# A change to a kernel

A Trainium2 kernel in Tile. Each change is traced through the code before it is run; then its result is given, and at the end why.

## The inputs

From the reference program:

~~~python
D_MODEL = 1024
BATCH = 1
SEQ = 512
DEPTH = 1
FOX_HEADS = 8
FOX_HEAD_DIM = 64
FOX_WIDTH = FOX_HEADS * FOX_HEAD_DIM
DIFF_HEADS = 4
DIFF_QK_DIM = 64
DIFF_V_DIM = 2 * DIFF_QK_DIM
DIFF_WIDTH = DIFF_HEADS * DIFF_V_DIM
BRANCH_WIDTH = 512
N_BRANCHES = 2
BLOCK_Q = 128
ROPE_THETA = 10000.0
NORM_EPS = 1e-6
SUBLN_EPS = 1e-5
SPLIT_SIZES = [
    FOX_WIDTH,
    FOX_WIDTH,
    FOX_WIDTH,
    FOX_HEADS,
    FOX_WIDTH,
    DIFF_HEADS * 2 * DIFF_QK_DIM,
    DIFF_HEADS * 2 * DIFF_QK_DIM,
    DIFF_WIDTH,
    DIFF_WIDTH,
    N_BRANCHES * D_MODEL,
]
N_IN = sum(SPLIT_SIZES)
SPLIT_POINTS = [int(v) for v in np.cumsum(SPLIT_SIZES)[:-1]]
MEM_LEN = 256
A_HEADS = 8
A_HEAD_DIM = 64
A_WIDTH = A_HEADS * A_HEAD_DIM
MOBA_BLOCK = 256
MOBA_TOPK = 3
Q_BLOCK = 128
G_HEADS = 4
G_WIDTH = D_MODEL - A_WIDTH
G_HEAD_V = G_WIDTH // G_HEADS
G_KEY_WIDTH = G_WIDTH // 2
G_HEAD_K = G_KEY_WIDTH // G_HEADS
G_GATE_RANK = 16
G_GATE_NORM = 16.0
G_CHUNK = 64
X_HEADS = 4
def setup_inputs(seed=0):
    out = dict(first_inputs(seed))
    for name, value in second_inputs(seed + 1).items():
        if name != "x":
            out[name + "_2"] = value
    return out
def setup_inputs(seed=0):
    import zlib
    import numpy as np
    out = dict(_drawn_inputs(seed))
    spreads = {}
    factors = {'b_gate_2': 3.925,
     'g_norm_2': 4.151,
     'norm_xattn_2': 8.0,
     'norm_mem_2': 8.0,
     'norm_mlp_2': 6.568}
    for name, (base, spread) in spreads.items():
        noise = np.random.default_rng([zlib.crc32(name.encode()), seed]).standard_normal(out[name].shape)
        drawn = base * np.exp(spread * noise) if base else spread * noise
        out[name] = __import__('jax').numpy.asarray(drawn.astype(out[name].dtype))
    for name, factor in factors.items():
        out[name] = (out[name] * factor).astype(out[name].dtype)
    return out
~~~

## The kernel

This version passes the check below. Parts that the changes do not touch are left out, as marked.

~~~python
import math
from contextlib import ExitStack
import numpy as np
import concourse.bass as bass
import concourse.tile as tile
from concourse import mybir
from concourse._compat import with_exitstack
from concourse.masks import make_identity
F32 = mybir.dt.float32
F32R = mybir.dt.float32r
U8 = mybir.dt.uint8
AF = mybir.ActivationFunctionType
ALU = mybir.AluOpType
PSUM = bass.MemoryType.PSUM
DRAM = bass.MemoryType.DRAM
P = 128
T = 512
D = 1024
NT = T // P
BIG = 1e30
HUGE = 3e38
LEVELS = (64, 32, 16, 8, 4, 2, 1)
NWIN = 640
IDLE = []
class Event:
    def __init__(self):
        self.at = None
class Weave:
    def __init__(self, tc):
        self.tc, self.nc = tc, tc.nc
        self.now, self.last = 0.0, None
        self.streams = []
    def _chain(self, cost):
        ins = self.nc.cur_bb.bb.instructions[-1]
        if self.last is not None:
            self.tc.add_manual_dep(ins, self.last, mybir.DependencyInfo(
                mybir.DependencyClass.NoSync, mybir.DependencyReason.DATA), reason="order")
        self.last = ins.name
        self.now += cost
    def mm(self, o, lhsT, rhs, start, stop):
        self.nc.tensor.matmul(o, lhsT, rhs, start=start, stop=stop)
        n, m = o.free_size(), o.partition_size()
        if rhs.dtype == F32R:
            self._chain(max(n * 0.4219, 107 if m > 64 else 53))
        else:
            self._chain(4 * max(n * 0.4219, 53))
    def mm3(self, o, lh, ll, rh, rl, start, stop):
        self.mm(o, lh, rh, start, False)
        self.mm(o, lh, rl, False, False)
        self.mm(o, ll, rh, False, stop)
    def transpose(self, o, i, ident):
        self.nc.tensor.transpose(o, i, ident)
        self._chain(109)
    def add(self, gen, first=False):
        item = [gen, 0.0, None]
        self.streams.insert(0, item) if first else self.streams.append(item)
    def run(self):
        while self.streams:
            soonest = None
            for item in list(self.streams):
                gen, at, ev = item
                if ev is not None:
                    if ev.at is None:
                        continue
                    at = ev.at
                if at <= self.now:
                    try:
                        y = next(gen)
                        item[1], item[2] = (0.0, y) if isinstance(y, Event) else (self.now + (y or 0.0), None)
                    except StopIteration:
                        self.streams.remove(item)
                    break
                soonest = at if soonest is None else min(soonest, at)
            else:
                assert soonest is not None, "streams wait for each other"
                assert self.now < 4e6
                IDLE.append((self.now, soonest - self.now))
                self.now = soonest
@with_exitstack
def two_block_kernel(ctx: ExitStack, tc: tile.TileContext, a: dict, out: bass.AP):
    nc = tc.nc
    x_in = a["x"][0]
    w_in, w_branch, w_out = a["w_in"][0], a["w_branch"][0], a["w_out"][0]
    w_in2, w_out2 = a["w_in_2"][0], a["w_out_2"][0]
    w_xq, w_xkv, w_xo = a["w_xq_2"][0], a["w_xkv_2"][0], a["w_xo_2"][0]
    w_up, w_down = a["w_up_2"][0], a["w_down_2"][0]
    const = ctx.enter_context(tc.tile_pool(name="const", bufs=1))
    wts = ctx.enter_context(tc.tile_pool(name="wts", bufs=4))
    big = ctx.enter_context(tc.tile_pool(name="big", bufs=1))
    small = ctx.enter_context(tc.tile_pool(name="small", bufs=8))
    dram = ctx.enter_context(tc.tile_pool(name="dram", bufs=1, space=DRAM))
    pe = Weave(tc)
    psum = ctx.enter_context(tc.tile_pool(name="psum", bufs=1, space=PSUM))
    free_at, taken = [0.0] * 8, {}
    def bank():
        i = min((z for z in range(8) if z not in taken.values()), key=lambda z: free_at[z])
        z = psum.tile([P, 512], F32, tag=f"b{i}", name=f"b{i}")
        taken[z.name] = i
        return z
    def put(z, lat=1500.0):
        free_at[taken.pop(z.name)] = pe.now + lat
    ident = const.tile([P, P], F32, name="ident")
    make_identity(nc, ident)
    ones = const.tile([P, P], F32R, name="ones")
    nc.vector.memset(ones.bitcast(F32), 1.0 / P)
    mhalf = const.tile([P, 1], F32, name="mhalf")
    nc.vector.memset(mhalf, -0.5)
    events = {}
    def ev(name):
        return events.setdefault(name, Event())
    def done(name, after=0.0):
        ev(name).at = pe.now + after
    def split(h, l, src, scale=None):
        hf = h.bitcast(F32)
        if scale is None:
            nc.scalar.copy(h, src)
            nc.vector.tensor_tensor(l, src, hf, op=ALU.subtract)
        else:
            nc.scalar.activation(h, src, AF.Copy, scale=scale)
            nc.vector.scalar_tensor_tensor(l, src, scale, hf, op0=ALU.mult, op1=ALU.subtract)
    def pair(pool, shape, tag, bufs=1):
        h = pool.tile(shape, F32R, tag=tag + "_h", name=tag + "_h", bufs=bufs)
        l = pool.tile(shape, F32R, tag=tag + "_l", name=tag + "_l", bufs=bufs)
        return h, l
    queue, loaded, early = [], [], []
    AHEAD = 2
    LATE2 = 4
    H2LAT, H2GAP = 9000.0, 1300.0
    TG = 6
    WAKE = 40
    LATE, LCUT = 3, 2
    LAT1, LATO, LATP = 5000.0, 5000.0, 5000.0
    def fetch(pool, src, bufs):
        c = src.shape[1]
        raw = pool.tile([P, src.shape[0] // P * c], F32, tag="raw", name="raw", bufs=bufs)
        nc.sync.dma_start(raw.rearrange("p (k c) -> p k c", c=c), src.rearrange("(k p) c -> p k c", p=P))
        return raw
    def load_w(src):
        k, c = src.shape[0] // P, src.shape[1]
        raw = early.pop(0) if early else fetch(wts, src, 2)
        wh = wts.tile([P, k * c], F32R, tag="wh", name="wh")
        wl = wts.tile([P, k * c], F32R, tag="wl", name="wl")
        split(wh, wl, raw)
        loaded.append(tuple(z.rearrange("p (k c) -> p k c", c=c) for z in (wh, wl)))
    def ahead(n):
        while len(loaded) < n and queue:
            load_w(queue.pop(0))
    def next_w(extra=AHEAD):
        ahead(1 + extra)
        return loaded.pop(0)
    class ProjT:
        def __init__(self, srcT, src, evac, need=(), name=None, lat=None, n=T):
            self.srcT, self.evac, self.need, self.name, self.lat, self.n = srcT, evac, need, name, lat or LATP, n
            self.kts = src.shape[0] // P
            cw = 1024 // self.kts
            self.blocks = [src[:, c:c + cw] for c in range(0, src.shape[1], cw)]
            self.cw = cw
            queue.extend(self.blocks)
        def part(self, acc, w, c, lo, hi):
            (xh, xl), (wh, wl) = self.srcT, w
            for k in range(self.kts):
                pe.mm3(acc[:, lo:hi], wh[:, k, c], wl[:, k, c], xh[:, k, lo:hi], xl[:, k, lo:hi],
                       k == 0, k == self.kts - 1)
                yield 0
        def run(self):
            for e in self.need:
                yield ev(e)
            m = 0
            for _ in self.blocks:
                w = next_w()
                for j in range(self.cw // P):
                    acc = bank()
                    yield from self.part(acc, w, slice(j * P, j * P + P), 0, self.n)
                    self.evac(m, acc[:, :self.n])
                    put(acc)
                    if self.name:
                        done(self.name if len(self.blocks) * self.cw == P else f"{self.name}{m}", self.lat)
                    m += 1
    class LateT:
        def __init__(self, jobs, first, last, cut):
            self.jobs, self.events, self.cut, self.held = jobs, (first, last), cut, []
        def first(self):
            for e in self.events[0]:
                yield ev(e)
            for i, j in enumerate(self.jobs):
                w, acc = next_w(min(AHEAD, len(self.jobs) - 1 - i)), bank()
                self.held.append((j, w, acc))
                yield from j.part(acc, w, slice(0, P), 0, self.cut)
        def rest(self):
            for e in self.events[1]:
                yield ev(e)
            for i, (j, w, acc) in enumerate(self.held):
                yield from j.part(acc, w, slice(0, P), self.cut, T)
                ahead(min(AHEAD, i + 1))
                j.evac(0, acc)
                put(acc)
                if j.name:
                    done(j.name, j.lat)
    class ProjN:
        def __init__(self, srcT, src, evac, need=(), tiles=None, name=None, nt=NT, depth=2, cut=0, knead=None,
                     kts=None, lat=2500.0):
            self.srcT, self.evac, self.need, self.tiles = srcT, evac, need, tiles
            self.name, self.nt, self.lat, self.cut, self.knead = name, nt, lat, cut, knead or {}
            self.n = src.shape[0] // (2 * P)
            self.flat = self.n - depth
            self.kts = kts or range(0, 2 * self.n, 2)
            queue.extend(src[k * P:(k + 2) * P, :] for k in self.kts)
        def go(self, i, k, t):
            s = slice(t * P, t * P + P)
            (xh, xl), (wh, wl) = self.srcT, self.ws[i]
            pe.mm3(self.accs[t], xh[:, self.kts[i] + k, s], xl[:, self.kts[i] + k, s], wh[:, k, :], wl[:, k, :],
                   i == 0 and k == 0, i == self.n - 1 and k == 1)
        def rows(self, lo, hi):
            for i in range(lo, min(hi, self.flat)):
                if i in self.knead:
                    yield ev(self.knead[i])
                self.ws.append(next_w())
                for k in range(2):
                    for t in range(self.nt):
                        self.go(i, k, t)
                        yield 0
        def first(self):
            for e in self.need:
                yield ev(e)
            self.accs = [bank() for _ in range(self.nt)]
            self.ws = []
            yield from self.rows(0, self.cut)
# ... lines 228 to 247 left out
        def run(self):
            yield from self.first()
            yield from self.rest()
    class Do:
        def __init__(self, f):
            self.run = f
    def stream(jobs):
        for j in jobs:
            yield from j.run()
    def sumsq(src, junk):
        ss = small.tile([P, 1], F32, tag="ss", name="ss", bufs=12)
        nc.scalar.activation(junk, src, AF.Square, scale=1.0 / 32, accum_out=ss)
        return ss
    def plus_eps(ss):
        nc.gpsimd.tensor_scalar(ss, ss, 1e-6, None, op0=ALU.add)
        return ss
    def rstd_of(parts):
        ms = parts[-1]
        if len(parts) == 1:
            plus_eps(ms)
        else:
            nc.gpsimd.tensor_tensor(ms, ms, parts[0], op=ALU.add)
        rs = small.tile([P, 1], F32, tag="rs", name="rs")
        nc.gpsimd.tensor_tensor(rs, ms, mhalf, op=ALU.pow)
        return rs
    def gain(pool, ap, bufs=2):
        g = pool.tile([P, D], F32, tag="gain", name="gain", bufs=bufs)
        nc.scalar.dma_start(g, ap.to_broadcast([P, D]))
        return g
    def norm_t(pool, src, g, dst, t, name, lat, gap=1700.0, parts=None, hot=True):
        xn = pool.tile([P, D], F32, tag="xn", name="xn", bufs=2)
# ... lines 279 to 294 left out
    class Att:
        def __init__(self, pool, wk_bufs, p_bufs, zg_bufs):
            self.pool, self.wk_bufs, self.p_bufs, self.zg_bufs = pool, wk_bufs, p_bufs, zg_bufs
            self.ptt = pair(pool, [P, 2560], "pt")
            self.free = [0, 1]
        def pts(self, j, i, nj=1, step=1, istep=0, w=P):
            return [bass.AP(z.tensor, z.offset + 384 * j + P * i, [list(z.ap[0]), [384 * step + P * istep, nj], [1, w]])
                    for z in self.ptt]
        def row(self, j, b):
            o = 2048 - 384 * j if b else 512 * j
            return [z[:, o:o + T - P * j] for z in self.ptt]
        def wk(self, name="wk", dtype=F32):
            return self.pool.tile([P, T], dtype, tag="wk", name=name, bufs=self.wk_bufs)
        def two(self, tag, dtype=F32R):
            return self.pool.tile([P, 2, T], dtype, tag=tag, name=tag, bufs=2)
        def stack_q(self, src, scale):
            q = self.two("q2")
            for c in range(2):
                own, other = slice(64 * c, 64 * c + 64), slice(64 - 64 * c, 128 - 64 * c)
                split(q[own, c, :], q[other, c, :], src[own, :], scale)
            return q
        def stack_k(self, src):
            k, l = self.two("k2"), self.pool.tile([P, T], F32R, tag="kl", name="kl", bufs=2)
            for c in range(2):
                own, other = slice(64 * c, 64 * c + 64), slice(64 - 64 * c, 128 - 64 * c)
                split(k[own, c, :], l[own, :], src[own, :])
                nc.gpsimd.tensor_copy(k[other, c, :], k[own, c, :])
            return k, l
        def o(self, tag="o", bufs=2):
            return self.pool.tile([P, T], F32, tag=tag, name=tag, bufs=bufs)
        def gate(self, z):
            th = self.wk("th")
            nc.scalar.activation(th, z, AF.Tanh, scale=0.5)
            zg = self.pool.tile([P, T], F32, tag="zg", name="zg", bufs=self.zg_bufs)
            nc.vector.scalar_tensor_tensor(zg, th, 1.0, z, op0=ALU.add, op1=ALU.mult)
            return zg
        def probs(self, s, n, window):
            p = self.pool.tile([P, T], F32, tag="p", name="p", bufs=self.p_bufs)
            m = small.tile([P, 1], F32, tag="m", name="m")
            nc.vector.tensor_tensor_reduce(out=p[:, :n], in0=s[:, :n], in1=window, scale=1.0, scalar=HUGE,
                                           op0=ALU.add, op1=ALU.min, accum_out=m)
            put(s)
            sm = small.tile([P, 1], F32, tag="sm", name="sm")
            nc.scalar.activation(p[:, :n], p[:, :n], AF.Exp, bias=m, scale=-1.0, accum_out=sm)
            r = small.tile([P, 1], F32, tag="r", name="r")
            nc.vector.reciprocal(r, sm)
            return p, r
        def transposed(self, p, i, b):
            tp = bank()
            for j in range(i + 1):
                k = i - j if b else j
                pe.transpose(tp[:, k * P:k * P + P], p[:, j * P:j * P + P], ident)
            if b:
                pts = [bass.AP(z.tensor, z.offset + 2048 - 384 * i, [list(z.ap[0]), [512, i + 1], [1, P]])
                       for z in self.ptt]
            else:
                pts = self.pts(0, i, i + 1)
            split(*pts, tp[:, :(i + 1) * P].rearrange("p (j s) -> p j s", s=P))
            put(tp)
        def scores(self, q, k, c, i):
            n = (i + 1) * P
            s = bank()
            qs, own = slice(i * P, i * P + P), slice(64 * c, 64 * c + 64)
            pe.mm(s[:, :n], q[:, c, qs], k[0][:, c, :n], True, False)
            pe.mm(s[:, :n], q[own, c, qs], k[1][own, :n], False, True)
            return s, n
# ... lines 361 to 377 left out
        def values128(self, v, h, b):
            av = bank()
            for j in range(NT):
                c = slice(j * P, T)
                e = slice(h * P, h * P + P)
                pe.mm3(av[:, c], v[0][:, j, e], v[1][:, j, e], *self.row(j, b), j == 0, j == NT - 1)
            self.free.append(b)
            o = self.o()
            nc.scalar.copy(o, av)
            put(av)
            return o
        def log_sigmoid(self, zs, shape):
            nas = [self.wk("na")[:shape[0], :shape[1]] for _ in zs]
            for z, na in zip(zs, nas):
                nc.vector.scalar_tensor_tensor(na, z, -1.0, z, op0=ALU.mult, op1=ALU.min)
                nc.scalar.activation(na, na, AF.Exp)
            for na in nas:
                nc.scalar.activation(na, na, AF.Ln, bias=1.0)
            for z, na in zip(zs, nas):
                nc.vector.scalar_tensor_tensor(z, z, 0.0, na, op0=ALU.min, op1=ALU.subtract)
# ... lines 398 to 418 left out
        def q_evac(self, store, scale):
            return lambda n, acc: store.append(self.stack_q(acc, scale))
        def k_evac(self, store):
            return lambda n, acc: store.append(self.stack_k(acc))
    def attention(free, units, ahead_of, behind):
        lat1 = lambda u: LAT1 + 4.0 * u["n"]
        pend, nxt, out, b = [], 0, None, None
        def finish():
            o, at, b, _ = out
            yield max(0.0, at - pe.now)
            for e in o.get("vneed", ()):
                yield ev(e)
            yield from o["out"](b) or ()
        for i, u in enumerate(units):
            while nxt < len(units) and nxt <= i + ahead_of:
                w = units[nxt]
                if nxt > i and any(ev(e).at is None or ev(e).at > pe.now for e in w["need"]):
                    break
                for e in w["need"]:
                    yield ev(e)
                with tc.high_priority():
                    pend.append((w["scores"](), pe.now + lat1(w)))
                nxt += 1
                yield 0
            if out is not None and (i - out[3] > behind or "out" in u):
                yield from finish()
                out = None
                yield 0
            st, at = pend.pop(0)
            yield max(0.0, at - pe.now)
            if b is None:
                while not [z for z in free if z or "keep0" not in u or ev(u["keep0"]).at]:
                    yield 300.0
                b = max(free) if "keep0" in u else free[0]
                free.remove(b)
            with tc.high_priority():
                u["turn"](st, b)
            if "out" in u:
                out, b = (u, pe.now + LATO, b, i), None
            yield 0
        yield from finish()
    def v64_evac(v):
        def f(t, acc):
            vv = v[t].rearrange("p (h c) -> p h c", c=P)
            split(vv[:, :, :64], vv[:, :, 64:], acc.rearrange("p (h c) -> p h c", c=64))
        return f
    def v128_evac(v):
        return lambda t, acc: split(v[0][:, t, :], v[1][:, t, :], acc)
    rows = dram.tile([8, P, NWIN], F32, name="rows")
    crow = dram.tile([8, T], F32, name="crow")
    x1 = dram.tile([T, D], F32, name="x1")
    hT = pair(big, [P, 8, T], "hT")
    mixT = pair(big, [P, 8, T], "mixT")
    def cols(base, t, n=1):
        return w_in[:, base + P * t:base + P * (t + n)]
    def cols2(base, t, n=1):
        return w_in2[:, base + P * t:base + P * (t + n)]
    def sub(z, k0, n):
        return z[0][:, k0:k0 + n, :], z[1][:, k0:k0 + n, :]
    vps = ctx.enter_context(ExitStack())
    vpool = vps.enter_context(tc.tile_pool(name="vpool", bufs=1))
    v3 = sub(mixT, 0, 4)
    tgs = ctx.enter_context(ExitStack())
    tgp = tgs.enter_context(tc.tile_pool(name="tgp", bufs=1))
    with tc.tile_pool(name="n1", bufs=2) as n1:
        xts = []
        vb = ProjN(hT, w_in[:, 3080:3592], v128_evac(v3), tiles=[f"h1_{t}" for t in range(NT)], name="vb", depth=4)
        for t in range(NT):
            xt = n1.tile([P, D], F32, tag="xt", name="xt", bufs=4)
            nc.sync.dma_start(xt, x_in[t * P:t * P + P, :])
            xts.append(xt)
            if t == 0:
                g = gain(n1, a["g_pre"])
            early.append(fetch(n1, queue[t], NT))
        warm = n1.tile([P, 1], F32, name="warm")
        nc.scalar.activation(warm, mhalf, AF.Square)
        wake = bank()
        for i in range(WAKE):
            pe.transpose(wake[:, i % 4 * P:i % 4 * P + P], ident, ident)
        put(wake)
        def first_norms():
            for t in range(NT):
                yield from norm_t(n1, xts[t], g, hT, t, "h1_", lat=6000.0 if t == 0 else 1000.0, gap=1200.0)
        pe.add(first_norms())
        pe.add(stream([vb]))
        pe.run()
    vt = vpool.tile([P, NT, 1024], F32R, tag="v", name="v")
    v4 = [vt[:, t, :] for t in range(NT)]
    with tc.tile_pool(name="a1", bufs=1) as a1:
        att = Att(a1, 3, 4, 4)
        win = a1.tile([P, T], F32, name="win")
        nc.gpsimd.memset(win, 0.0)
        nc.gpsimd.affine_select(win, win, pattern=[[-1, T]], compare_op=ALU.is_ge, fill=BIG,
                                base=T - P, channel_multiplier=1)
        wf = a1.tile([P, 8, 8], F32, name="wf")
        nc.scalar.dma_start(wf, w_in[:, 1536:1544].rearrange("(k p) c -> p k c", p=P))
        wfh, wfl = pair(a1, [P, 8, 8], "wfs")
        split(wfh, wfl, wf)
        bf = a1.tile([8, 1], F32, name="bf")
        nc.scalar.dma_start(bf, a["b_forget"].rearrange("o h -> h o"))
        def forget():
            fs = bank()
            for k in range(8):
                pe.mm3(fs[:8, :], wfh[:, k, :], wfl[:, k, :], hT[0][:, k, :], hT[1][:, k, :], k == 0, k == 7)
                yield 0
            cs = att.wk("cs")[:8, :]
            nc.vector.tensor_scalar(cs, fs[:8, :], bf, None, op0=ALU.add)
            put(fs)
            att.log_sigmoid([cs], (8, T))
            one8 = att.wk("one8")[:8, :]
            nc.vector.memset(one8, 1.0)
            c8 = att.wk("c8")[:8, :]
            nc.vector.tensor_tensor_scan(c8, one8, cs, 0.0, op0=ALU.mult, op1=ALU.add)
            nc.gpsimd.dma_start(crow, c8)
            done("crow", 9000.0)
        rc = a1.tile([P, T], F32, tag="wn", name="rc", bufs=2)
        nc.scalar.dma_start(rc, a["c_cos"])
        rsn = a1.tile([P, T], F32, tag="wn", name="rsn", bufs=2)
        nc.scalar.dma_start(rsn, a["c_sin"])
        lv = []
        for nm in ("lambda_q1", "lambda_k1", "lambda_q2", "lambda_k2"):
            lt = att.wk(nm)[:, :64]
            nc.scalar.dma_start(lt, a[nm].to_broadcast([P, 64]))
            lv.append(lt)
        les = []
        for i in range(2):
            ld = a1.tile([P, 1], F32, name=f"ld{i}")
            nc.vector.scalar_tensor_tensor(lv[2 * i], lv[2 * i], 1.0, lv[2 * i + 1], op0=ALU.mult, op1=ALU.mult,
                                           accum_out=ld)
            nc.scalar.activation(ld, ld, AF.Exp)
            les.append(ld)
        lam = a1.tile([P, 1], F32, name="lam")
        nc.vector.tensor_tensor(lam, les[0], les[1], op=ALU.subtract)
        lam_init = 0.8 - 0.6 * math.exp(-0.3 * 0)
        nc.vector.tensor_scalar(lam, lam, lam_init, None, op0=ALU.add)
        gs = a1.tile([P, 1], F32, name="gs")
        nc.scalar.dma_start(gs, a["g_subln"].rearrange("o e -> e o"))
        nc.vector.tensor_scalar(gs, gs, 0.5 * (1.0 - lam_init), None, op0=ALU.mult)
        eps5 = a1.tile([P, 1], F32, name="eps5")
        nc.vector.memset(eps5, 1e-5)
        def rope_evac(store, scale=None):
            def f(n, acc):
                raw, sw = att.wk("raw"), att.wk("sw")
                nc.scalar.copy(raw, acc)
                for b in range(4):
                    nc.sync.dma_start(sw[32 * b:32 * b + 32], raw[32 * (b ^ 1):32 * (b ^ 1) + 32])
                nc.vector.tensor_tensor(raw, raw, rc, op=ALU.mult)
                nc.gpsimd.tensor_tensor(sw, sw, rsn, op=ALU.mult)
                nc.vector.tensor_tensor(raw, raw, sw, op=ALU.add)
                store.append(att.stack_q(raw, scale) if scale else att.stack_k(raw))
            return f
        def bias_rows():
            tab = a1.tile([32, 8], F32, name="tab")
            nc.scalar.dma_start(tab, a["rp_table_2"])
            th, tl = pair(a1, [32, 8], "tabs")
            split(th, tl, tab)
            yield ev("dk0")
            for c, n in ((slice(0, 512), 2), (slice(512, NWIN), 8)):
                w = c.stop - c.start
                raw = att.wk("hot")[:32, :w]
                nc.scalar.dma_start(raw, a["c_hot"][:, c])
                hot = att.wk("hotr", F32R)[:32, :w]
                nc.scalar.copy(hot, raw)
                far = tgp.tile([P, T], F32, tag="tg", name="far", bufs=TG)[:8, :w]
                nc.scalar.dma_start(far, a["c_far"][:, c])
                yield 12000.0
                s = bank()
                pe.mm(s[:8, :w], th, hot, True, False)
                pe.mm(s[:8, :w], tl, hot, False, True)
                nc.vector.tensor_tensor(far, s[:8, :w], far, op=ALU.add)
                put(s)
                for h in range(0, 8, n):
                    nc.gpsimd.dma_start(rows[h:h + n, :, c], far[h:h + n].unsqueeze(1).to_broadcast([n, P, w]))
            done("rows")
        qs, ks, zgs, dq, dk, dz = [], [], [], [], [], []
        def fox_qk(t):
            need = [f"foxs{t - 2}"] if t > 1 else [f"diffs{t + 2}"]
            return [ProjT(hT, cols(0, t), att.q_evac(qs, -0.125), need, f"q{t}"),
                    ProjT(hT, cols(512, t), att.k_evac(ks), need, f"k{t}")]
        def fox_z(t):
            return [ProjT(hT, cols(1544, t), lambda n, acc: zgs.append(att.gate(acc)), [f"dn{t // 2}"], name=f"z{t}")]
        def diff_qk(h):
            need = [f"diffs{h - 2}"] if h > 1 else []
            return [ProjT(hT, cols(2056, h), rope_evac(dq, -0.125), need, f"dq{h}", 12000.0),
                    ProjT(hT, cols(2568, h), rope_evac(dk), need, f"dk{h}", 12000.0)]
        def diff_z(h):
            return [ProjT(hT, cols(3592, h), lambda n, acc: dz.append(att.gate(acc)), name=f"dz{h}")]
        th = {}
        def g_evac(b, m0):
            def f(n, acc):
                t = tgp.tile([P, T], F32, tag="tg", name="tg", bufs=TG)
                nc.scalar.activation(t, acc, AF.Tanh, scale=0.5)
                th[b, m0 + n] = t
            return f
        mT = []
        def b_evac(b, m0):
            def f(n, acc):
                t = th[b, m0 + n]
                nc.vector.scalar_tensor_tensor(t, t, 1.0, acc, op0=ALU.add, op1=ALU.mult)
                if b == 0:
                    nc.gpsimd.tensor_tensor(t, t, th[1, m0 + n], op=ALU.add)
                    split(mT[0][:, m0 + n, :], mT[1][:, m0 + n, :], t, 0.5)
            return f
        def gates(c, b):
            return [ProjT(hT, cols(4104 + 1024 * b, 2 * c, 2), g_evac(b, 2 * c))]
        def branch(b, c, need=()):
            return [ProjT(sub(mixT, 4 * b, 4), w_branch[b][:, 256 * c:256 * c + 256], b_evac(b, 2 * c), need,
                          name=f"br{b}{c}_")]
        jobs = diff_qk(0) + diff_qk(1) + diff_z(0) + diff_z(1)
        jobs += [ProjN(hT, w_in[:, 1024:1536], v64_evac(v4), name="va")] + diff_qk(2) + [Do(forget)] + diff_z(2) + diff_z(3)
        jobs += diff_qk(3) + gates(0, 1) + fox_qk(0) + fox_z(0) + fox_z(1) + fox_qk(1) + fox_z(2) + fox_z(3)
        jobs += branch(1, 0, ["dn1"]) + fox_qk(2) + gates(1, 1) + fox_qk(3) + branch(1, 1) + gates(0, 0)
        def fox_unit(h, i, us={}, wns={}):
            t = h // 2
            u = {"need": [f"q{t}", f"k{t}", "crow"], "n": 128 * (i + 1), "keep0": "diff3"}
            last = slice(i * P, i * P + P)
            def scores():
                if i == NT - 1:
                    for g in ([0, 1] if h == 0 else [h + 1] if h < 7 else []):
                        wns[g] = a1.tile([P, T], F32, tag="wn", name="wn", bufs=2)
                        nc.gpsimd.dma_start(wns[g], crow[g:g + 1, :].to_broadcast([P, T]))
                s, n = att.scores(qs[t], ks[t], h % 2, i)
                if h % 2 and i == 0:
                    done(f"foxs{t}")
                nc.gpsimd.tensor_tensor(wns[h][:, last], wns[h][:, last], win[:, T - P:], op=ALU.add)
                p, r = att.probs(s, n, wns[h][:, :n])
                nc.vector.tensor_scalar(p[:, :n], p[:, :n], r, None, op0=ALU.mult)
                return p
            def out(b):
                if h % 2 == 0:
                    us[t] = att.o()
                att.values64(v4, h, us[t], b)
                if h % 2:
                    z = us[t]
                    nc.vector.tensor_tensor(z, z, zgs[t], op=ALU.mult)
                    split(mixT[0][:, t, :], mixT[1][:, t, :], z, 0.5)
                    done(f"fox{t}")
            u["scores"], u["turn"] = scores, lambda p, b: att.transposed(p, i, b)
            if i == 0:
                u["out"], u["vneed"] = out, ["va"] + ["diff3", f"z{t}"] * (h % 2)
            return u
        def diff_unit(h, i, os=[]):
            u = {"need": [f"dq{h}", f"dk{h}"], "n": 128 * (i + 1) + 300}
            def scores():
                pr = []
                for b in range(2):
                    s, n = att.scores(dq[h], dk[h], b, i)
                    pr.append(att.probs(s, n, win[:, T - n:]))
                if i == NT - 1:
                    done(f"diffs{h}")
                (p1, r1), (p2, r2) = pr
                nc.vector.tensor_scalar(p2[:, :n], p2[:, :n], r2, lam, op0=ALU.mult, op1=ALU.mult)
                nc.vector.scalar_tensor_tensor(p1[:, :n], p1[:, :n], r1, p2[:, :n], op0=ALU.mult, op1=ALU.subtract)
                return p1
            def out(b):
                os.append(att.values128(v3, h, b))
                done(f"diff{h}")
                if h % 2:
                    pe.add(att.head_norms(os[h - 1:h + 1], gs, dz[h - 1:h + 1], mixT, 3 + h, eps5, f"dn{h // 2}"), True)
            u["scores"], u["turn"] = scores, lambda p, b: att.transposed(p, i, b)
            if i == NT - 1:
                u["out"], u["vneed"] = out, ["vb", f"dz{h}"] + ([f"dn{h // 2 - 1}"] if h > 1 else [])
            return u
        pe.add(bias_rows())
        pe.add(attention(att.free, [diff_unit(h, i) for h in range(4) for i in range(NT)], 1, 1))
        pe.add(attention(att.free, [fox_unit(h, i) for h in range(8) for i in reversed(range(NT))], 2, 1))
        pe.add(stream(jobs))
        pe.run()
    with tc.tile_pool(name="m1", bufs=1) as m1:
# ... lines 688 to 690 left out
        ys = [m1.tile([P, D], F32, tag="y", name="y", bufs=4) for _ in range(NT)]
        xts, yss = {}, {}
        def y_norm(t, y):
            rs, ss = rstd_of(yss[t]), []
            junk = m1.tile([P, D], F32, tag="xn", name="junk", bufs=2)
            for c in (slice(0, 512), slice(512, D)):
                nc.vector.scalar_tensor_tensor(y[:, c], y[:, c], rs, xts[t][:, c], op0=ALU.mult, op1=ALU.add)
                ss.append(sumsq(y[:, c], junk[:, c]))
            plus_eps(ss[0])
            yield from norm_t(m1, y, gn, hT, t, "h2_", H2LAT, H2GAP, ss)
        def y_evac(c):
            def f(t, acc):
                s = slice(512 * c, 512 * c + 512)
                ss = sumsq(acc, ys[t][:, s])
                nc.vector.tensor_tensor(ys[t][:, s], acc, gp[:, s], op=ALU.mult)
                yss.setdefault(t, []).append(ss if c else plus_eps(ss))
                if c == 1:
                    xts[t] = m1.tile([P, D], F32, tag="xt", name="xt", bufs=1)
                    nc.scalar.dma_start(xts[t], x_in[t * P:t * P + P, :])
                    pe.add(y_norm(t, ys[t]), True)
            return f
# ... lines 712 to 716 left out
        def gqk(t):
            return [ProjT(hT, cols2(1536, t), None, name=f"qg{t}"), ProjT(hT, cols2(1792, t), None, name=f"kg{t}")]
        gqks = gqk(0) + gqk(1)
        h2 = [f"h2_{t}" for t in range(NT)]
# ... lines 721 to 726 left out
    with tc.tile_pool(name="a2", bufs=1) as a2:
        att = Att(a2, 6, 3, 2)
        gn2 = a2.tile([P, 1], F32, name="gn2")
        nc.gpsimd.dma_start(gn2, a["g_norm_2"].rearrange("o e -> e o"))
        nc.vector.tensor_scalar(gn2, gn2, 0.5, None, op0=ALU.mult)
        eps6 = a2.tile([P, 1], F32, name="eps6")
        nc.vector.memset(eps6, 1e-6)
        msk = a2.tile([P, 8, P], U8, name="msk")
# ... lines 735 to 740 left out
        ws = a2.tile([P, 2, 8, 16], F32R, tag="wn", name="wgs", bufs=2)
# ... lines 742 to 745 left out
        ws = a2.tile([P, 2, 256], F32R, tag="wn", name="wus", bufs=2)
        wuh, wul = ws[:16, 0], ws[:16, 1]
        split(wuh, wul, wu)
        bg = a2.tile([P, 2], F32, name="bg")
        nc.gpsimd.dma_start(bg, a["b_gate_2"][0].rearrange("(t p) -> p t", p=P))
        qg, kg, bc, tots, tot2s, zgs = [], [], [], [], [], []
        def decays():
# ... lines 753 to 757 left out
            for k in range(8):
                pe.mm3(gl[:16, :], wgh[:, k, :], wgl[:, k, :], hT[0][:, k, :], hT[1][:, k, :], k == 0, k == 7)
                yield 0
            glh, gll = att.wk("glh", F32R)[:16, :], att.wk("gll", F32R)[:16, :]
# ... lines 762 to 775 left out
            for t in range(2):
                b = a2.tile([P, T], F32, name=f"bc{t}")
                nc.vector.tensor_tensor_scan(b, keep, zs[t], 0.0, op0=ALU.mult, op1=ALU.add)
                bc.append(b)
                tot = a2.tile([P, NT + 1], F32, name=f"tot{t}")
# ... lines 781 to 787 left out
        def gl_evac(store, tag, t, scale):
            def f(n, acc):
                if t == 0:
                    both[tag] = att.two(tag, F32)
                z = both[tag][:, t, :]
                nc.scalar.activation(z, acc, AF.Copy, scale=scale)
                store.append(z)
            return f
        ats = []
        def blocks(x, y, h, l):
            s = bank()
            part = slice(64 * (h % 2), 64 * (h % 2) + 64)
            for b in range(NT):
                c = slice(b * P, b * P + P)
                pe.mm(s[:, c], x[part, c], y[part, c], True, True)
            nc.vector.copy_predicated(ats[h], msk[:, l:l + 1, :].to_broadcast([P, NT, P]),
                                      s.rearrange("p (b c) -> p b c", c=P))
            put(s)
        def level(t, w):
            q, k, b = qg[t], kg[t], bc[t]
            dd = att.wk("dd")
            b3, d3 = [z.rearrange("p (m s) -> p m s", s=2 * w) for z in (b, dd)]
            q4, k4, d4 = [z.rearrange("p (m u s) -> p m u s", u=2, s=w) for z in (q, k, dd)]
            nc.vector.tensor_tensor(d3, b3, b3[:, :, w - 1:w].to_broadcast([P, T // (2 * w), 2 * w]), op=ALU.subtract)
            nc.scalar.activation(d4[:, :, 1, :], d4[:, :, 1, :], AF.Exp, scale=1.0 / 16)
            nc.scalar.activation(d4[:, :, 0, :], d4[:, :, 0, :], AF.Exp, scale=-1.0 / 16)
            nc.vector.tensor_tensor(d4[:, :, 1, :], q4[:, :, 1, :], d4[:, :, 1, :], op=ALU.mult)
            nc.gpsimd.tensor_tensor(d4[:, :, 0, :], k4[:, :, 0, :], d4[:, :, 0, :], op=ALU.mult)
            return dd, pe.now + 4500.0
        def gla_scores():
            for t in range(2):
                for h in (2 * t, 2 * t + 1):
                    at = a2.tile([P, NT, P], F32, tag="at", name="at", bufs=4)
# ... lines 821 to 837 left out
            q, k, b = qg[t], kg[t], bc[t]
            e1, e2 = att.wk("e1"), att.wk("e2")
            for i in range(NT):
                c = slice(i * P, i * P + P)
                if i % 2:
                    nc.scalar.activation(e1[:, c], b[:, c], AF.Exp, scale=1.0 / 16)
                else:
                    nc.scalar.activation(e1[:, c], b[:, c], AF.Exp, scale=-1.0 / 16, bias=tots[t][:, i:i + 1])
            r1, rq, rk = [z.rearrange("p (m u s) -> p m u s", u=2, s=P) for z in (e1, q, k)]
            nc.vector.tensor_tensor(r1[:, :, 1, :], r1[:, :, 1, :], rq[:, :, 1, :], op=ALU.mult)
            nc.gpsimd.tensor_tensor(r1[:, :, 0, :], r1[:, :, 0, :], rk[:, :, 0, :], op=ALU.mult)
            nc.scalar.activation(e2[:, 0:P], b[:, 0:P], AF.Exp, scale=-1.0 / 16, bias=tot2s[t])
            nc.scalar.activation(e2[:, P:2 * P], b[:, P:2 * P], AF.Exp, scale=-1.0 / 16, bias=tots[t][:, 1:2])
            nc.scalar.activation(e2[:, 2 * P:3 * P], b[:, 2 * P:3 * P], AF.Exp, scale=1.0 / 16)
            nc.scalar.activation(e2[:, 3 * P:], b[:, 3 * P:], AF.Exp, scale=1.0 / 16, bias=tots[t][:, 2:3])
            nc.gpsimd.tensor_tensor(e2[:, :2 * P], e2[:, :2 * P], k[:, :2 * P], op=ALU.mult)
            nc.vector.tensor_tensor(e2[:, 2 * P:], e2[:, 2 * P:], q[:, 2 * P:], op=ALU.mult)
            done(f"gla{t}", 6000.0)
            return e1, e2
        def gla_out():
            yield ev("levels")
            es = [across(t) for t in range(2)]
            os = []
            for h in range(4):
                t = h // 2
                e1, e2 = es[t]
                yield ev(f"gla{t}")
                while 0 not in att.free:
                    yield 300.0
                att.free.remove(0)
                part = slice(64 * (h % 2), 64 * (h % 2) + 64)
                s1, s2 = bank(), bank()
                for i in (0, 2):
                    pe.mm(s1[:, i * P:i * P + P], e1[part, i * P:i * P + P], e1[part, (i + 1) * P:(i + 2) * P], True, True)
                for i in range(2):
                    pe.mm(s2[:, i * 256:i * 256 + 256], e2[part, i * P:i * P + P], e2[part, 2 * P:], True, True)
                split(*att.pts(0, 0, NT, 1, 1), ats[h])
                split(*att.pts(0, 1, 2, 2, 2), s1.rearrange("p (b u c) -> p b u c", u=2, c=P)[:, :, 0, :])
                split(*att.pts(0, 2, 2, 1, 0, 256), s2.rearrange("p (b c) -> p b c", c=256))
                put(s1)
                put(s2)
                yield 4000.0
                yield ev("vg")
                os.append(att.values128(v3, h, 0))
                done(f"go{h}")
                yield 0
                if h % 2:
                    yield ev(f"rg{t}_1")
                    yield from att.head_norms(os[h - 1:], gn2, zgs[h - 1:h + 1], mixT, 3 + h, eps6, f"gn{t}")
        qs, ks = [], []
        def moba_unit(h, i, us={}, wns={}):
            t = h // 2
            u = {"need": [f"mq{t}", f"mk{t}"] + ["rows"] * (h + i == 0), "n": 128 * (i + 1)}
            part = slice(64 * (h % 2), 64 * (h % 2) + 64)
            def scores():
                if i == 0:
                    for g in ([0, 1] if h == 0 else [h + 1] if h < 7 else []):
                        wns[g] = a2.tile([P, T], F32, tag="wn", name="wn", bufs=2)
                        nc.gpsimd.dma_start(wns[g], bass.AP(rows.tensor, rows.offset + g * P * NWIN + 127,
                                                            [[NWIN - 1, P], [1, T]]))
                s, n = att.scores(qs[t], ks[t], h % 2, i)
                if h % 2 and i == NT - 1:
                    done(f"mobas{t}")
                p, r = att.probs(s, n, wns[h][:, T - n:])
                nc.vector.tensor_scalar(p[:, :n], p[:, :n], r, None, op0=ALU.mult)
                return p
            def out(b):
                if h % 2 == 0:
                    us[t] = att.o("mo", 1)
                att.values64(v4, h, us[t], b)
                if h % 2:
                    split(mixT[0][:, t, :], mixT[1][:, t, :], us[t])
                    done(f"moba{t}")
                    done(f"mo{t}", 2500.0)
            u["scores"], u["turn"] = scores, lambda p, b: att.transposed(p, i, b)
            if i == 0:
                u["keep0"] = "go3"
            if i == NT - 1:
                u["out"], u["vneed"] = out, ["mva"] + ["go3"] * (h == 1)
            return u
        def mq(t):
            need = ["gla1"] if t == 1 else [f"mobas{t - 2}"] if t > 1 else []
            return [ProjT(hT, cols2(0, t), att.q_evac(qs, -0.125), need, f"mq{t}"),
                    ProjT(hT, cols2(512, t), att.k_evac(ks), need, f"mk{t}")]
        for t in range(2):
            gqks[2 * t].evac = gl_evac(qg, "q2", t, 0.125)
            gqks[2 * t + 1].evac = gl_evac(kg, "k2", t, 1.0)
        def rg(t):
            return [ProjT(hT, cols2(2576, 2 * t, 2), lambda n, acc: zgs.append(att.gate(acc)), ["gn0"] * t, name=f"rg{t}_")]
        jobs = [Do(late.rest)] + gqks[LATE2:] + [Do(decays), ProjN(hT, w_in2[:, 2048:2560], v128_evac(v3), name="vg")] + mq(0) + rg(0) + mq(1)
        jobs += [ProjN(hT, w_in2[:, 1024:1536], v64_evac(v4), name="mva")]
        jobs += rg(1) + mq(2) + mq(3)
        out2 = [ProjN(mixT, w_out2[:, 512 * c:512 * c + 512], None, cut=0 if c else 3, depth=4 * c, kts=[4, 6, 0, 2],
                      need=["gn0", "gn1"]) for c in range(2)]
        out2[0].knead = {2: "mo1", 3: "mo3"}
        jobs.append(Do(out2[0].first))
        pe.add(attention(att.free, [moba_unit(h, i) for h in range(8) for i in range(NT)], 2, 1))
        pe.add(gla_out())
        pe.add(gla_scores())
        pe.add(stream(jobs))
        pe.run()
    vps.close()
    xres = ctx.enter_context(tc.tile_pool(name="xres", bufs=1)).tile([P, NT, D], F32, name="xres")
    nc.gpsimd.dma_start(xres, x1.rearrange("(t p) d -> p t d", p=P))
    def add_res(pool, g, name, lat, gap, hot=True):
        parts = {}
        def evac(c):
            def f(t, acc):
                y = xres[:, t, 512 * c:512 * c + 512]
                with tc.high_priority():
                    nc.vector.tensor_tensor(y, acc, y, op=ALU.add)
                    ss = sumsq(y, acc)
                    parts.setdefault(t, []).append(ss if c else plus_eps(ss))
                if c == 1:
                    pe.add(norm_t(pool, xres[:, t, :], g, hT, t, name, lat, gap, parts[t], hot), True)
            return f
        return evac
    with ExitStack() as xa:
        x2 = xa.enter_context(tc.tile_pool(name="x2", bufs=1))
        kx = pair(x2, [P, 8, 256], "kx")
        vx = pair(x2, [P, 2, D], "vx")
        with tc.tile_pool(name="x2n", bufs=1) as x2n:
            memT = pair(x2n, [P, 8, 256], "memT")
            gx = gain(x2n, a["norm_xattn_2"])
            gm = gain(x2n, a["norm_mem_2"])
            def mem_norms():
                for t in range(2):
                    xt = x2n.tile([P, D], F32, tag="xt", name="xt", bufs=2)
                    nc.gpsimd.dma_start(xt, a["mem_2"][0][t * P:t * P + P, :])
                    yield from norm_t(x2n, xt, gm, memT, t, "mem", 18000.0 if t == 0 else 4000.0, 1700.0)
            def vx_evac(c):
                def f(t, acc):
                    s = slice(512 * c, 512 * c + 512)
                    split(vx[0][:, t, s], vx[1][:, t, s], acc)
                return f
            ro = add_res(x2n, gx, "h3_", 9000.0, 2500.0, False)
            for c in range(2):
                out2[c].evac = ro(c)
            jobs = [Do(out2[0].rest), out2[1]]
            jobs.append(ProjT(memT, w_xkv[:, :D], lambda n, acc: split(kx[0][:, n, :], kx[1][:, n, :], acc),
                              ["mem0", "mem1"], "kx", n=256))
            jobs += [ProjN(memT, w_xkv[:, D + 512 * c:D + 512 * c + 512], vx_evac(c), nt=2, name=f"vx{c}") for c in range(2)]
            pe.add(mem_norms())
            pe.add(stream(jobs))
            pe.run()
        x2 = xa.enter_context(tc.tile_pool(name="x2b", bufs=1))
        qx, pts = {}, {}
        free = [0, 1]
        def q_evac(h):
            def f(n, acc):
                if n == 0:
                    qx[h] = pair(x2, [P, 2, T], "qx", bufs=2)
                split(qx[h][0][:, n, :], qx[h][1][:, n, :], acc, 1.0 / 16)
            return f
        def cross_unit(h, i):
            u = {"need": [f"qx{h}_1"] + [f"h3_{t}" for t in range(4)], "n": 256}
            qi = slice(i * P, i * P + P)
            def scores():
                q = qx[h]
                s = bank()
                for d in range(2):
                    pe.mm3(s[:, :256], q[0][:, d, qi], q[1][:, d, qi], kx[0][:, 2 * h + d, :], kx[1][:, 2 * h + d, :],
                           d == 0, d == 1)
                if i == NT - 1:
                    done(f"cxs{h}")
                m = small.tile([P, 1], F32, tag="m", name="m")
                nc.vector.tensor_reduce(m, s[:, :256], axis=mybir.AxisListType.X, op=ALU.max, negate=True)
                p = x2.tile([P, 256], F32, tag="px", name="px", bufs=3)
                sm = small.tile([P, 1], F32, tag="sm", name="sm")
                nc.scalar.activation(p, s[:, :256], AF.Exp, bias=m, accum_out=sm)
                put(s)
                r = small.tile([P, 1], F32, tag="r", name="r")
# ... lines 1010 to 1012 left out
            def turn(p, b):
                if i == 0:
                    pts[h] = pair(x2, [P, 2, T], "ptx", bufs=2)
                pt = pts[h]
                tp = bank()
                for j in range(2):
                    pe.transpose(tp[:, j * P:j * P + P], p[:, j * P:j * P + P], ident)
                split(pt[0][:, :, qi], pt[1][:, :, qi], tp[:, :256].rearrange("p (j s) -> p j s", s=P))
                put(tp)
# ... lines 1022 to 1038 left out
            return u
        jobs = [ProjT(hT, w_xq[:, 256 * h:256 * h + 256], q_evac(h),
                      [f"h3_{t}" for t in range(4)] + ([f"cxs{h - 2}"] if h > 1 else []), f"qx{h}_") for h in range(4)]
        gml = gain(x2, a["norm_mlp_2"], bufs=1)
# ... lines 1043 to 1046 left out
        def u_evac(m):
            def f(n, acc):
                r = relu[m % 2]
                nc.scalar.activation(r, acc, AF.Relu)
                nc.vector.tensor_tensor(r, acc, r, op=ALU.mult)
                split(uT[0][:, m, :], uT[1][:, m, :], r)
            return f
        uT, relu = [], []
        h4 = [f"h4_{t}" for t in range(4)]
        def up(m, s=0):
            return ProjT(hT, w_up[:, 2048 * s + P * m:2048 * s + P * m + P], u_evac(m), need=[] if s else h4,
                         name=f"u{s}_{m}", lat=3000.0)
        late = LateT([up(m) for m in range(LATE)], h4[:LCUT], h4[LCUT:], LCUT * P)
        pe.add(stream(jobs + res + [Do(late.first)]))
        pe.run()
    with tc.tile_pool(name="f2", bufs=1) as f2:
        gf = gain(f2, a["norm_final_2"].rearrange("(o d) -> o d", o=1), bufs=1)
        uT += pair(f2, [P, 16, T], "uT")
        relu += [f2.tile([P, T], F32, name=f"relu{i}") for i in range(2)]
        fin = {}
        def d_evac(s, c):
            def f(t, acc):
# ... lines 1069 to 1074 left out
                if c == 1:
                    rs = rstd_of(fin[t])
                    for q in range(2):
                        e = slice(512 * q, 512 * q + 512)
                        o = f2.tile([P, T], F32, tag="o", name="o", bufs=3)
# ... lines 1080 to 1110 left out
_INS = ["x", "g_pre", "w_in", "b_forget", "lambda_q1", "lambda_k1", "lambda_q2", "lambda_k2", "g_subln",
# ... lines 1112 to 1114 left out
def kernel(**inputs):
# ... lines 1116 to 1119 left out
    for name, v in [(n, inputs[n]) for n in _INS] + list(_constants().items()):
        v = np.ascontiguousarray(v)
        arrays[f"in_{name}"] = v
        aps[name] = nc.dram_tensor(f"in_{name}", v.shape, mybir.dt.from_np(v.dtype), kind="ExternalInput").ap()
    out = nc.dram_tensor("out_0", (1, T, D), F32, kind="ExternalOutput").ap()
# ... lines 1125 to 1129 left out
~~~

## The check

Each version is built for the chip and then run in the instruction-level simulator with its race detector on. The run must end, and the outputs must be finite and agree with the reference within bounds. A version can fail by a data race, a semaphore race, a deadlock, NaN or inf, wrong values, a read of memory that it has not written, or a refusal by the build. The simulator fills memory that was never written with NaN and refuses most reads of bytes that still belong to an earlier tile. Tile gives a tile its slot at its first write; tiles of one tag take their slots in the order in which the code first writes them, while other ready work may be reordered; a deadlock over slots is found when the kernel is built.

## Change 1, to the kernel above

~~~diff
--- before.py
+++ after.py
@@ -126,7 +126,7 @@
     AHEAD = 2
     LATE2 = 4
     H2LAT, H2GAP = 9000.0, 1300.0
-    TG = 6
+    TG = 5
     WAKE = 40
     LATE, LCUT = 3, 2
     LAT1, LATO, LATP = 5000.0, 5000.0, 5000.0
@@ -505,7 +505,7 @@
     vt = vpool.tile([P, NT, 1024], F32R, tag="v", name="v")
     v4 = [vt[:, t, :] for t in range(NT)]
     with tc.tile_pool(name="a1", bufs=1) as a1:
-        att = Att(a1, 3, 4, 4)
+        att = Att(a1, 4, 4, 4)
         win = a1.tile([P, T], F32, name="win")
         nc.gpsimd.memset(win, 0.0)
         nc.gpsimd.affine_select(win, win, pattern=[[-1, T]], compare_op=ALU.is_ge, fill=BIG,
~~~

### Trace

1. Hunk by hunk.
 - `TG = 6` becomes `TG = 5`: the slot count of tag "tg" in pool `tgp`, used by `far` in `bias_rows` and by `t` in `g_evac`. Each slot is 512 fp32 = 2048 bytes per partition.
 - `Att(a1, 3, 4, 4)` becomes `Att(a1, 4, 4, 4)`: `wk_bufs` goes from 3 to 4. Tag "wk" in pool `a1` has slots of 2048 bytes. The `Att(a2, 6, 3, 2)` object is untouched.

2. Is there space? While `a1` is open, `tgp` shrinks by 2048 bytes and `a1` grows by 2048, a net of 0. While `m1` is open with `tgp`, the sum falls. No new tile shape or operand appears, so the size question closes on those two numbers.

3. Does a fourth "wk" slot expose an unwritten byte or lose an order? In `rope_evac`, `raw` is written by `nc.scalar.copy(raw, acc)`. `sw` is filled by four DMAs over partitions 0-31, 32-63, 64-95 and 96-127, so all 128 are written before `nc.gpsimd.tensor_tensor(sw, sw, rsn...)`. In `forget`, `cs`, `one8` and `c8` are written on 8 partitions and read on 8. The four lambda tiles take four slots at once, where earlier the fourth waited for the first product. Every reader names its own tile object, so more slots only remove waits. This closes.

4. Tag "tg", in code order. `bias_rows` makes `far` twice. Their last readers are the `nc.gpsimd.dma_start(rows...)` copies, which depend on nothing later, so both slots come back.

5. `gates(c, b)` covers 256 columns. With `kts` = 8, `cw` is 128, giving two blocks and two evacuations. In `jobs`: `gates(0, 1)` writes `th[1,0]`, `th[1,1]`; `gates(1, 1)` writes `th[1,2]`, `th[1,3]`; `gates(0, 0)` writes `th[0,0]`, `th[0,1]`.

6. Do the b = 1 branches free any? `b_evac(1, m0)` runs `scalar_tensor_tensor(t, t, 1.0, acc...)` in place and skips the `if b == 0` body. The result is read only by `nc.gpsimd.tensor_tensor(t, t, th[1, m0 + n], op=ALU.add)` in the b = 0 branch. All four `th[1,*]` therefore stay live through `branch(1, 1)`.

7. No `branch(0, ...)` is in the `a1` job list. At its end the live tiles are `th[1,0..3]`, `th[0,0]` and `th[0,1]`: six. Six slots held exactly that. With five, the first five gate tiles fill the tag, and the write `nc.scalar.activation(t, acc, AF.Tanh, scale=0.5)` for `th[0,1]` has no slot until a b = 0 evacuation releases `th[1,0]` or `th[0,0]`.

8. Can that release come while the activation waits? It needs the matmuls of `branch(0, 0)`, traced after `a1`'s `pe.run()`, since they read `mixT` tiles 0-3 and the last comes from the fox unit h = 7, i = 0. `_chain` fixes the TensorE order. The stalled activation still holds its PSUM bank, although `put(acc)` has already removed it from `taken` in Python and set `free_at` to `pe.now + 1500`.

9. Does a later `bank()` pick that bank first? If so, the new tile waits for the activation, the activation waits for the "tg" slot, and the slot waits for a matmul placed behind the new bank's matmul: a closed cycle. `bank()` takes the lowest `free_at`, so the eight banks rotate. Each remaining fox unit takes one bank in `scores` and one in `transposed`, and each head takes at least one in its values.

10. How many remain after `gates(0, 0)`? Its need list is empty and it follows `fox_qk(3)` and `branch(1, 1)`: 24 matmuls of about 216 ns for the branch and 48 for the gates, about 15.6 us of stream work. Heads 6 and 7 bring eight units that start only `LATP` = 5 us after `k3`, each with 5.5 to 7 us between scores and turn, at most three in flight, and a further 5 us before an output. The gates probably end first, leaving some tail units plus the branch's own bank. A rough count gives five to ten calls, near the eight-bank turn, so this is likely but not certain.

11. The order of the jobs in `m1` is left out, as is the body of `values64`. Any job placed there before `branch(0, 0)` adds bank calls; a further `gates` job there would also queue behind `th[0,1]` for the same tag.

12. Weighing. Memory contents stay right, since a slot is never reused before its release, so races and wrong values are not suggested. The wk hunk closes on full writes. What remains is six live tiles on five slots, whose release lies in a later phase behind a fixed TensorE order and a rotating set of banks. The forecast is a slot deadlock found at build; the way to a pass is that fewer than eight banks are taken before the first b = 0 evacuation.

Verdict before the run: it deadlocks (chance of passing: 36 in 100).

### Result

The version deadlocked.

~~~text
DeadlockException: Deadlock detected!
Tile tg_3030 (needed by I-3031, InstActivation from kernel.py::610) is waiting for a slot of tag 'tg' (without tag= or offset=, a tile's tag is its name) of pool 'tgp' (bufs=5); all of that tag's slots are held by tg_1571, tg_1604, tg_2577, tg_2610, tg_2918.
Tile wh_3195 (needed by I-3197, InstTensorCopy from kernel.py::116) is waiting for a slot of tag 'wh' (without tag= or offset=, a tile's tag is its name) of pool 'wts' (bufs=4); all of that tag's slots are held by wh_3110, wh_3116, wh_3122, wh_3162.
Tile raw_3266 (needed by I-3267, InstDMACopy from kernel.py::136) is waiting for a slot of tag 'raw' (without tag= or offset=, a tile's tag is its name) of pool 'wts' (bufs=2); all of that tag's slots are held by raw_3193, raw_3226.
Tile b2_3079 (needed by I-3080, InstMatmult from kernel.py::41) is waiting for a slot of tag 'b2' (without tag= or offset=, a tile's tag is its name) of pool 'psum' (bufs=1); all of that tag's slots are held by b2_2920.
If the tiles on a line above must be live at the same time, raise bufs= for their tag or give some of them another tag.
  line 1125, in kernel: with tile.TileContext(nc, schedule_with_timeline_sim=True) as tc:
~~~

## Trying a fix

Steps 7 to 9 found it. `tg_3030` is `th[0,1]`; five earlier gate tiles, `tg_1571` to `tg_2918`, hold `bufs=5`. Its blocked activation I-3031 retains `b2_2920`, so `b2_3079` stops TensorE. The last gate pair must come after the fox bank calls.

~~~diff
--- before.py
+++ after.py
@@ -629,4 +629,5 @@
         jobs += diff_qk(3) + gates(0, 1) + fox_qk(0) + fox_z(0) + fox_z(1) + fox_qk(1) + fox_z(2) + fox_z(3)
         jobs += branch(1, 0, ["dn1"]) + fox_qk(2) + gates(1, 1) + fox_qk(3) + branch(1, 1) + gates(0, 0)
+        jobs[-1].need = ["fox3"]
         def fox_unit(h, i, us={}, wns={}):
             t = h // 2
~~~

`fox3` is set after the last fox output, so no attention bank call follows the stalled gate; `branch(0, 0)` can then take another bank and release `th[1,0]`. Both counts of the change stay, and no space is added; restoring `TG = 6` would need 2048 bytes where a count of the printed tiles leaves only a few hundred. The risk is the left-out job order in `m1`, if many banks precede that branch. Chance of passing: 84 in 100.

The patched version passed the check.

The run confirms that five "tg" slots suffice once `gates(0, 0)` waits for `fox3`; nothing was run on a chip. The patch cures the fault for the check and keeps both counts. It gives up that pair's overlap with the fox tail, for `th[0,0]` too, which had a slot. "must come after" is too strong for the pair: only the write of `th[0,1]` lacked a slot. That write still waits for a release in `m1`; that so few banks are taken there before `branch(0, 0)` rests on left-out lines and on the passing run. The space count is untested.

## Why change 1 failed

A writer may wait for a slot only if the release can still be reached without a resource that it holds. This comes from the code and the message: the tile gets its slot at its first write, the accumulator keeps its bank until that write has run, and `_chain` fixes the TensorE order. Before the change, `TG = 6` matched the six gate tiles live at the end of `a1`, so none of those six had to wait for a release in `m1`.

On a chip. The build stops while the instructions are being ordered, so no program exists and nothing reaches a chip.

The trace in hindsight. The forecast was right. Steps 7 and 9 decided it: the first with the count of live tiles on slots, the second with the link through a reused bank.

Step 10's "five to ten calls" was a rough guess; the failing run shows that a bank came round before a release, though not after how many calls. Steps 8 and 11 rested partly on left-out lines. Step 3's finding that four wk slots are harmless is supported by the patched version, which keeps four. It also keeps `TG = 5`, so a sixth tile without a slot is not fatal by itself; the bank calls that follow it decide.

To carry over. When a change lowers a tag's slot count, count the tiles live together up to the instruction that releases the first. Then check whether that release stands behind a fixed engine order that also needs a resource the stalled writer still holds, here a PSUM bank.
